# A change to a kernel

A Trainium2 kernel in Tile. Each change is traced through the code before it is run; then its result is given, and at the end why.

## The inputs

From the reference program:

~~~python
D_MODEL = 1024
BATCH = 1
SEQ = 512
DEPTH = 2
RWKV_WIDTH = D_MODEL // 2
RWKV_HEAD_DIM = 64
RWKV_HEADS = RWKV_WIDTH // RWKV_HEAD_DIM
W_LORA = 64
A_LORA = 64
G_LORA = 128
RWKV_PROJ = 3 * RWKV_WIDTH + W_LORA + A_LORA + G_LORA
RWKV_NORM_EPS = 64e-5
POOL_WINDOWS = (2, 4, 8, 16)
POOL_GROUPS = len(POOL_WINDOWS)
POOL_WIDTH = D_MODEL // 2
POOL_GROUP_DIM = POOL_WIDTH // POOL_GROUPS
EVEN_PROJ = RWKV_PROJ + POOL_WIDTH
CONV_CHANNELS = D_MODEL // 2
CONV_WIDTH = 31
RET_WIDTH = D_MODEL // 2
RET_HEAD_DIM = 64
RET_HEADS = RET_WIDTH // RET_HEAD_DIM
RET_CHUNK = 128
ROPE_BASE = 10000.0
ODD_PROJ = 2 * CONV_CHANNELS + 4 * RET_WIDTH
MIX_WIDTH = D_MODEL
MOE_GROUPS = 4
EXPERTS_PER_GROUP = 8
N_EXPERTS = MOE_GROUPS * EXPERTS_PER_GROUP
TOP_K_IN_GROUP = 2
D_EXPERT = 128
ALPHA = (2.0 * DEPTH) ** 0.25
BETA = (8.0 * DEPTH) ** -0.25
LN_EPS = 1e-5
kernel_name = "hybrid_rwkv7_pool_conformer_retention_hmoe"
_first_inputs = setup_inputs
~~~

The reference program's inputs, by name, type and shape:

~~~text
x: float32 [1, 512, 1024]
ev_w_in: float32 [1, 1024, 2304]
ev_mu: float32 [1, 1792]
ev_w0: float32 [1, 512]
ev_w2: float32 [1, 64, 512]
ev_a0: float32 [1, 512]
ev_a2: float32 [1, 64, 512]
ev_g2: float32 [1, 128, 512]
ev_k_k: float32 [1, 512]
ev_k_a: float32 [1, 512]
ev_r_k: float32 [1, 8, 64]
ev_lnx_g: float32 [1, 512]
ev_lnx_b: float32 [1, 512]
ev_pool_w: float32 [1, 4, 128, 128]
ev_pool_scale: float32 [1, 512]
ev_w_out: float32 [1, 1024, 1024]
od_w_in: float32 [1, 1024, 3072]
od_conv_w: float32 [1, 31, 512]
od_conv_b: float32 [1, 512]
od_cln_g: float32 [1, 512]
od_cln_b: float32 [1, 512]
od_gn_g: float32 [1, 512]
od_gn_b: float32 [1, 512]
od_w_out: float32 [1, 1024, 1024]
ln_mix_g: float32 [2, 1024]
ln_mix_b: float32 [2, 1024]
rg_w: float32 [2, 1024, 4]
rg_b: float32 [2, 4]
re_w: float32 [2, 1024, 32]
re_b: float32 [2, 32]
e_w1: float32 [2, 32, 1024, 128]
e_w3: float32 [2, 32, 1024, 128]
e_w2: float32 [2, 32, 128, 1024]
ln_ffn_g: float32 [2, 1024]
ln_ffn_b: float32 [2, 1024]
~~~

## The kernel

This version passes the check below. Parts that the changes do not touch are left out, as marked.

~~~python
import math
from contextlib import ExitStack
import concourse.bass as bass
import concourse.tile as tile
from concourse import mybir
from concourse.masks import make_identity
from concourse._compat import with_exitstack
F32 = mybir.dt.float32
F32R = mybir.dt.float32r
BF16 = mybir.dt.bfloat16
I32 = mybir.dt.int32
AF = mybir.ActivationFunctionType
OP = mybir.AluOpType
AX = mybir.AxisListType
PSUM = bass.MemoryType.PSUM
DRAM = bass.MemoryType.DRAM
D = 1024
S = 512
NT = S // 128
KT = D // 128
ALPHA = 4.0 ** 0.25
LN_EPS = 1e-5
RWKV_EPS = 64e-5
EM05 = math.exp(-0.5)
MANUAL = True
class Flow:
    HOP = {"PE": 0.2, "V": 0.13, "A": 0.2, "G": 0.13, "D": 0.0}
    def __init__(self, nc, slack=0.0, lead=1.1):
        self.nc, self.slack, self.lead = nc, slack, lead
        self.free = {e: 0.0 for e in ("PE", "V", "A", "G", "D")}
        self.made, self.used, self.rings, self.place, self.rooms, self.log = {}, {}, {}, {}, {}, []
        self.version = 0
        self.done = set()
        self.columns, self.warm = {}, {0: False}
        self.pe, self.V, self.A, self.G, self.D = (
            Flow.Engine(self, n, e) for n, e in (("PE", nc.tensor), ("V", nc.vector), ("A", nc.scalar), ("G", nc.gpsimd),
                                                 ("D", nc.sync)))
    class Engine:
        def __init__(self, flow, name, engine):
            self.flow, self.name, self.engine = flow, name, engine
        def __getattr__(self, op):
            f = getattr(self.engine, op)
            def call(*args, **kw):
                r = f(*args, **kw)
                self.flow.note(self.name, op, args, kw, r)
# ... lines 46 to 52 stand in the diff
        if e == "PE":
            n = math.prod(out.shape[1:])
# ... lines 55 to 71 stand in the diff
        out, ins = (kw["out"] if "out" in kw else aps[0]), []
        for v in aps:
            if v is not out:
                ins.append(v)
        t0 = self.free["D" if op == "dma_start" else e]
        for v in ins:
            t0 = max(t0, self.at(v, e))
        k = out.tensor.name
        if k not in self.made:
            n, ring = self.enter(out.tensor)
            bufs = out.tensor.bufs or out.tensor.tag_meta.bufs
            if n >= bufs:
                t0 = max(t0, self.used.get(ring[n - bufs], 0.0) + 0.1)
# ... lines 85 to 91 stand in the diff
        self.made[k] = (ready, d)
        self.used[k] = max(self.used.get(k, 0.0), ready)
        for v in ins:
            k = v.tensor.name
            self.used[k] = max(self.used.get(k, 0.0), t1)
        self.log.append((e, op, t0, t1, r, getattr(self, 'cur', '-')))
    def enter(self, tensor):
        ring = self.rings.setdefault(tensor.tag, [])
        if tensor.name not in self.place:
            self.place[tensor.name] = len(ring)
            ring.append(tensor.name)
        return self.place[tensor.name], ring
    TICK, enough = 3.4133, 3300
    def is_warm(self, k):
        return k > 0 and self.columns.get(k - 1, 0.0) >= self.enough
    def clocked(self, t, c, out, lhs, op):
        passes = 1 if op == "transpose" or lhs.dtype != F32 else 2
        cols = passes * math.prod(out.shape[1:]) * lhs.shape[0] / 128
        left = c
        while left > 1e-9:
            k = int(t / self.TICK + 1e-9)
            rate = 1.0 if self.is_warm(k) else 0.5
            d = min(left / rate, (k + 1) * self.TICK - t)
            self.columns[k] = self.columns.get(k, 0.0) + cols * d * rate / c
            left -= d * rate
            t += d
        return t
    def at(self, v, e):
        t, s = self.made.get(v.tensor.name, (0.0, "D"))
        if s == e:
            return t + (0.0 if e == "PE" else 0.06 if e == "A" else 0.127)
        return t + self.HOP[s] + (0.16 if e == "PE" else 0.0)
    def wait(self, *keys):
        while not set(keys) <= self.done:
            yield None
    def take(self, pool, shape, name, bufs):
        taken = self.rooms.setdefault(name, [])
        while len(taken) >= bufs and not taken[-bufs]:
            yield None
        t = pool.tile(shape, F32, name=name)
        self.enter(t.tensor)
        taken.append(False)
        self.version += 1
        return t, (taken, len(taken) - 1)
    def give(self, room):
        room[0][room[1]] = True
        self.version += 1
    def run(self, streams):
        state = [[g, None] for g in streams]
        for st in state:
            st[1] = next(st[0])
        while state:
            best, moved = None, False
            k, part = divmod(self.free["PE"], self.TICK)
            short = self.columns.get(k, 0.0) < self.enough * self.lead * part / self.TICK
            for st in sorted(state, key=lambda st: not (short and st[0].__name__ == "dense")):
                while st[1] is None:
                    n = len(self.done), self.version
                    try:
                        st[1] = next(st[0])
                    except StopIteration:
                        state.remove(st)
                        moved = True
                        break
                    if st[1] is None and n == (len(self.done), self.version):
                        break
                    moved = True
                if st[1] is None:
                    continue
                e, needs = st[1]
                t = max([self.free[e]] + [self.at(v, e) for v in needs])
                if best is None or t < best[0] - self.slack:
                    best = t, st
            if best is None:
                if not moved:
                    raise RuntimeError("every stream is blocked")
                continue
            st = best[1]
            self.cur = st[0].__name__
            try:
# ... lines 172 to 208 left out
class Kernel:
# ... lines 210 to 230 left out
        self.xp = self.ctx.enter_context(self.tc.tile_pool(name="xp", bufs=1))
# ... lines 232 to 239 left out
    def mixer0(self):
        nc, tc, a = self.nc, self.tc, self.a
        flow = self.flow = Flow(nc)
        V, G, A, PE = flow.V, flow.G, flow.A, flow.pe
# ... lines 244 to 246 left out
        with ctx:
            enter = ctx.enter_context
            sp = enter(tc.tile_pool(name="m0", bufs=1))
# ... lines 250 to 256 left out
            py = enter(tc.tile_pool(name="py", bufs=1, space=PSUM))
# ... lines 258 to 277 left out
                    raws[n] = wp.tile([128, nk, m], F32, name="wr")
                    flow.D.dma_start(raws[n], w[128 * r0:128 * (r0 + nk), c0:c0 + m].rearrange("(k p) c -> p k c", p=128))
            def halve(raw, eng, e):
                hi = wp.tile(list(raw.shape), F32R, name="wh")
                lo = wp.tile(list(raw.shape), F32R, name="wl")
                nk, n = raw.shape[1:]
# ... lines 284 to 342 left out
            bank = lambda pool, shape, name: flow.take(pool, [128] + shape, name, 2)
# ... lines 344 to 351 left out
            def unit(parts):
# ... lines 353 to 356 left out
                for k, (lhs, rhs) in enumerate(parts):
# ... lines 358 to 366 left out
            def dense():
                for n, job in enumerate(jobs):
# ... lines 369 to 376 left out
                    else:
                        left = pT if job[0] == "p" else yT
                        for t, h in tokens(job[2]):
                            ts = slice(128 * t, 128 * t + 128)
                            c = slice(0, 512) if job[2] is not None else slice(512 * h, 512 * h + 512)
                            yield from unit([([q[:, k, ts] if left is pT else q[k][:, ts] for q in left],
                                              [w[:, i, c] for w in wt]) for i, k in enumerate(job[1])])
# ... lines 384 to 386 left out
            def evacuate():
                n, begun = -1, set()
                for job in jobs:
                    if not isinstance(job, int):
                        for t, h in tokens(job[2]):
# ... lines 392 to 394 left out
                            xs = self.x[:, t, 512 * h:512 * h + 512]
                            V.scalar_tensor_tensor(xs, xs, 1.0 if (t, h) in begun else ALPHA, units[n], op0=OP.mult, op1=OP.add)
# ... lines 397 to 431 left out
            def product(needs, shape, f, e):
                ps, room = yield from bank(pm, shape, "pm")
# ... lines 434 to 444 left out
            def prep():
                for i in range(4):
# ... lines 447 to 455 left out
                    flow.give(room)
# ... lines 457 to 462 left out
                    flow.give(room)
# ... lines 464 to 494 left out
                    flow.give(room)
# ... lines 496 to 509 left out
                    flow.give(room)
# ... lines 511 to 516 left out
                    flow.give(room)
# ... lines 518 to 522 left out
            def across(ps, lhsT, rhs, out="p", **kw):
                kw = kw or dict(start=True, stop=True)
                for c in range(4):
                    for s in range(2):
                        for h in range(2):
                            p = h ^ s
                            i, o = (H2[h], H2[p]) if out == "p" else (H2[p], H2[h])
                            mm(ps[h if out == "p" else p][o:o + 64, c], lhsT(c, h, p)[i:i + 64], rhs(c, h, p)[i:i + 64], **kw)
            mk = lambda n: masks[:, n, :].unsqueeze(1).to_broadcast([128, 4, 64])
            idb = self.idc.unsqueeze(1).to_broadcast([128, 4, 64])
            def pair(shape):
                out = []
                for _ in range(2):
                    out.append((yield from bank(pi, shape, "pi")))
                return out
            def solve():
                for i in range(4):
# ... lines 540 to 544 left out
                    by = d["by"] = dp.tile([128, 2, 4, 2, 64], F32, name="by")
# ... lines 546 to 549 left out
                    for h, (ps, room) in enumerate(pss):
# ... lines 551 to 557 left out
                        flow.give(room)
# ... lines 559 to 572 left out
                    for lev in range(1, 6):
                        X = []
                        for g in range(2):
                            ps, room = yield from bank(pi, [4, 64], "pi")
# ... lines 577 to 580 left out
                            flow.give(room)
                            if lev + 2 < 6:
                                level_mask(lev + 2, g, G)
                        for g in range(2):
                            ps, room = yield from bank(pi, [4, 64], "pi")
# ... lines 586 to 593 left out
                            flow.give(room)
                    yield from wait(("side", i))
                    aa, wu = d["aa"], []
                    for h in range(2):
                        ps, room = yield from bank(pi, [4, 2, 64], "pi")
# ... lines 599 to 606 left out
                        flow.give(room)
# ... lines 608 to 614 left out
                    for p, (ps, room) in enumerate(pss):
# ... lines 616 to 619 left out
                        flow.give(room)
# ... lines 621 to 633 left out
                    for p, (ps, room) in enumerate(pss):
                        yield "V", (ps,)
                        V.tensor_tensor(N[:, :, p], ps, pcol[:, :, p:p + 1].to_broadcast([128, 4, 64]), op=OP.mult)
                        flow.give(room)
                    done.add(("in", i))
            def side():
                for i in range(4):
# ... lines 641 to 658 left out
                    flow.give(room)
# ... lines 660 to 663 left out
                    flow.give(room)
# ... lines 665 to 668 left out
                    flow.give(room)
# ... lines 670 to 675 left out
                    for _ in range(2):
                        pss.append((yield from bank(pm, [4, 2, 64], "pm")))
                    yield "PE", (d["kt"], ar)
                    across([ps for ps, _ in pss], lambda c, h, p: k8[:, 2 * c + p], lambda c, h, p: ar[:, :, 2 * c + p])
                    for h, (ps, room) in enumerate(pss):
# ... lines 681 to 684 left out
                        flow.give(room)
# ... lines 686 to 690 left out
                    flow.give(room)
# ... lines 692 to 694 left out
                    flow.give(room)
# ... lines 696 to 699 left out
            def states():
                for i in range(4):
# ... lines 702 to 722 left out
                    for c in range(1, 8):
                        if c < 7:
                            ps, room = yield from bank(pm, [64], "pm")
# ... lines 726 to 730 left out
                            flow.give(room)
# ... lines 732 to 744 left out
            def heads():
                for i in range(4):
# ... lines 747 to 761 left out
                    G.tensor_tensor(rs, rs, self.nhalf.unsqueeze(2).to_broadcast([128, 2, 4]), op=OP.pow)
# ... lines 763 to 779 left out
                    flow.give(room)
# ... lines 781 to 791 left out
            def pools():
                for g in range(4):
# ... lines 794 to 810 left out
                    flow.give(room)
# ... lines 812 to 820 left out
            def room(pool, name):
                def take(shape):
                    t, r = yield from bank(pool, shape, name)
                    return t, lambda: flow.give(r)
# ... lines 825 to 827 left out
    def mixer1(self):
        nc, tc, a, x = self.nc, self.tc, self.a, self.x
        flow = self.flow = Flow(nc)
        V, G, A, PE = flow.V, flow.G, flow.A, flow.pe
        mm = PE.matmul
        ctx = ExitStack()
        with ctx:
            enter = ctx.enter_context
            wp = enter(tc.tile_pool(name="w1", bufs=2))
            bp = enter(tc.tile_pool(name="b1", bufs=2))
            sp = enter(tc.tile_pool(name="m1", bufs=1))
            pp = enter(tc.tile_pool(name="pp1", bufs=2, space=PSUM))
            pt = enter(tc.tile_pool(name="pt1", bufs=2, space=PSUM))
# ... lines 841 to 845 left out
                    ("qkv", 4), ("qkv", 5), ("gr", 0), ("gr", 1), ("oc", 0), ("oc", 1), ("or", 0), ("or", 1)]
            shapes = {"conv": lambda i: (W, 0, KT, ((512 + 128 * i, 128), (128 * i, 128))),
                      "qkv": lambda i: (W, 0, KT, ((1024 + 256 * i, 256),)),
                      "gr": lambda i: (W, 0, KT, ((2560 + 256 * i, 256),)),
                      "oc": lambda h: (Wo, 0, 4, ((512 * h, 512),)),
                      "or": lambda h: (Wo, 4, 4, ((512 * h, 512),))}
            raws, halved = {}, {}
            def fetch(n):
                if n < len(jobs):
                    w, r, nk, cols = shapes[jobs[n][0]](jobs[n][1])
                    raws[n] = wp.tile([128, nk, sum(m for _, m in cols)], F32, name="wr")
                    c0 = 0
                    for c, m in cols:
                        flow.D.dma_start(raws[n][:, :, c0:c0 + m],
                                         w[128 * r:128 * (r + nk), c:c + m].rearrange("(k p) c -> p k c", p=128))
                        c0 += m
            fetch(0)
            vec = sp.tile([128, 36], F32, name="vec1")
            nc.sync.dma_start(vec, a["c_odd"])
            cb, clg, clb, gng, gnb = (vec[:, 4 * i:4 * i + 4] for i in range(5))
            lfg, lfb = vec[:, 20:28], vec[:, 28:36]
            cwr = sp.tile([31, 512], F32, name="cwr")
            nc.sync.dma_start(cwr, a["od_conv_w"][0])
            fetch(1)
            rows = sp.tile([128, 2, D], F32, name="rows", tag="sgr")
            for i, n in enumerate(("ln_ffn_g", "ln_ffn_b")):
                nc.sync.dma_start(rows[:, i], a[n][0].unsqueeze(0).to_broadcast([128, D]))
            cs = sp.tile([128, NT, 2, 32], F32, name="cs")
            nc.sync.dma_start(cs, a["c_rot"])
            dm = sp.tile([128, 8, 128], F32, name="dm")
            nc.sync.dma_start(dm, a["c_decay"])
            xz = sp.tile([128, 4, 128], F32, name="xz")
            nc.sync.dma_start(xz, a["c_xi"])
            ze = sp.tile([128, 12], F32, name="ze")
            nc.sync.dma_start(ze, a["c_zeta"])
            xT = self.x_room()
            acc = [sp.tile([128, S], F32, name=f"acc{i}") for i in range(4)]
            qkv = [sp.tile([128, 3, 512], F32, name=f"qkv{t}") for t in range(NT)]
            cw = sp.tile([128, 4, 31], F32, name="cw")
            mc, mr, us, rn, units, sgr = [], {}, {}, {}, [], []
            done, wait = flow.done, flow.wait
            bank = lambda pool, shape, name: flow.take(pool, [128] + shape, name, 2)
            def weights():
                for n in range(len(jobs)):
                    if n >= 2:
                        yield from wait(("wdone", n - 2))
                    raw = raws.pop(n)
                    hi = wp.tile(list(raw.shape), F32R, name="wh")
                    lo = wp.tile(list(raw.shape), F32R, name="wl")
                    cuts = [slice(0, raw.shape[1] // 2), slice(raw.shape[1] // 2, raw.shape[1])]
                    for k in cuts:
                        yield "A", (raw,)
                        A.copy(hi[:, k], raw[:, k])
                    for i, k in enumerate(cuts):
                        e = "V" if n < 3 and i else "G"
                        yield e, (hi,)
                        (V if e == "V" else G).tensor_tensor(lo[:, k], raw[:, k], hi[:, k].bitcast(F32), op=OP.subtract)
                    halved[n] = hi, lo
                    done.add(("w", n))
                    fetch(n + 2)
            def join(t):
                xs = x[:, t, :]
                st = bp.tile([128, 2, 6], F32, name=f"jst{t}", bufs=1)
                for h in range(2):
                    yield "V", (xs,)
                    V.bn_stats(st[:, h, :], xs[:, 512 * h:512 * h + 512])
                mv = bp.tile([128, 2], F32, name=f"jmv{t}", bufs=1)
                V.bn_aggr(mv, st.rearrange("p a b -> p (a b)"))
                rs = bp.tile([128, 1], F32, name=f"jrs{t}", bufs=1)
                V.tensor_scalar(rs, mv[:, 1:2], LN_EPS, None, op0=OP.add)
                yield "G", (rs,)
                G.tensor_tensor(rs, rs, self.nhalf, op=OP.pow)
                yield "V", (rs,)
                nm = bp.tile([128, 1], F32, name=f"jnm{t}", bufs=1)
                V.scalar_tensor_tensor(nm, mv[:, 0:1], -1.0, rs, op0=OP.mult, op1=OP.mult)
                yield "A", (nm,)
                A.activation(xs, xs, AF.Identity, scale=rs, bias=nm)
                for g in range(2):
                    ps, room = yield from bank(pt, [4, 128], "pt")
                    yield "PE", (xs,)
                    for k in range(4):
                        c = 128 * (4 * g + k)
                        PE.transpose(ps[:, k], x[:, t, c:c + 128], self.ident)
                    xf = bp.tile([128, 4, 128], F32, name="xf")
                    e = "V" if g else "A"
                    yield e, (ps,)
                    for k in range(4):
                        c = 4 * g + k
                        if g:
                            V.tensor_scalar(xf[:, k], ps[:, k], lfg[:, c:c + 1], lfb[:, c:c + 1], op0=OP.mult, op1=OP.add)
                        else:
                            A.activation(xf[:, k], ps[:, k], AF.Identity, scale=lfg[:, c:c + 1], bias=lfb[:, c:c + 1])
                    flow.give(room)
                    ts = slice(128 * t, 128 * t + 128)
                    yield "A", (xf,)
                    A.copy(xT[0][g][:, :, ts], xf)
                    e = "G" if g else "V"
                    yield e, (xT[0][g],)
                    (G if g else V).tensor_tensor(xT[1][g][:, :, ts], xf, xT[0][g][:, :, ts].bitcast(F32), op=OP.subtract)
                done.add(("xT", t))
                if t == NT - 1:
                    done.add("xT")
            def affine():
                yield from wait("xT")
                for t in range(NT):
                    for i, op in enumerate((OP.mult, OP.add)):
                        yield "G", (x, rows)
                        G.tensor_tensor(x[:, t, :], x[:, t, :], rows[:, i], op=op)
                    done.add(("xn", t))
            def kernels():
                ps, room = yield from bank(pt, [4, 31], "pt")
                yield "PE", (cwr,)
                for i in range(4):
                    PE.transpose(ps[:, i, :], cwr[:, 128 * i:128 * i + 128], self.ident[:31, :31])
                yield "V", (ps,)
                V.tensor_copy(cw, ps)
                flow.give(room)
                done.add("cw")
            def taps(ids):
                yield from wait("cw")
                for i in ids:
                    yield from wait(("u", i))
                    u = us[i]
                    yield "V", (u,)
                    V.tensor_scalar(acc[i], u[:, 30:], cw[:, i, 30:31], cb[:, i:i + 1], op0=OP.mult, op1=OP.add)
                    for j in range(30):
                        yield "V", (acc[i],)
                        V.scalar_tensor_tensor(acc[i], u[:, j:j + S], cw[:, i, j:j + 1], acc[i], op0=OP.mult, op1=OP.add)
                    done.add(("conv", i))
            def unit(parts, n=S):
                k0 = len(units)
                if k0 >= 2:
                    yield from wait(("read", k0 - 2))
                ps = None
                for k, (lhs, rhs) in enumerate(parts):
                    yield "PE", (lhs[0], lhs[1], rhs[0], rhs[1])
                    if ps is None:
                        ps = pp.tile([128, n], F32, name="pp")
                        units.append(ps)
                    for p, q in ((0, 0), (0, 1), (1, 0)):
                        mm(ps, lhs[p], rhs[q], start=k == 0 and p + q == 0, stop=k == len(parts) - 1 and p == 1)
                done.add(("unit", k0))
            def dense():
                wts = {}
                for n, (what, i) in enumerate(jobs):
                    yield from wait(("w", n))
                    wt = halved.pop(n)
                    if what == "qkv":
                        for t in range(NT):
                            yield from wait(("xT", t))
                            ts = slice(128 * t, 128 * t + 128)
                            yield from unit([([q[k // 4][:, k % 4, ts] for q in xT], [w[:, k, :] for w in wt]) for k in range(KT)], 256)
                    elif what in ("conv", "gr"):
                        yield from wait("xT")
                        for j in range(2):
                            yield from unit([([w[:, k, 128 * j:128 * j + 128] for w in wt], [q[k // 4][:, k % 4, :] for q in xT])
                                             for k in range(KT)])
                        if (what, i) == ("gr", 1):
                            done.add("x^T")
                    elif what == "oc":
                        for t in range(NT):
                            yield from wait("mc")
                            ts = slice(128 * t, 128 * t + 128)
                            yield from unit([([m[:, k, ts] for m in mc], [w[:, k, :] for w in wt]) for k in range(4)])
                        if i:
                            done.add("room")
                    else:
                        wts[i] = wt
                        if not i:
                            continue
                        for t in range(NT):
                            yield from wait(("mr", t))
                            for h in range(2):
                                yield from unit([([m[:, k] for m in mr[t]], [w[:, k, :] for w in wts[h]]) for k in range(4)])
                            done.add(("mr out", t))
                    done.add(("wdone", n))
            def rotate(ps, dst, t):
                src = ps.rearrange("p (h j e) -> p h j e", h=4, j=2)
                d4 = dst.rearrange("p (h j e) -> p h j e", h=4, j=2)
                cosb = cs[:, t, 0].unsqueeze(1).to_broadcast([128, 4, 32])
                sinb = cs[:, t, 1].unsqueeze(1).to_broadcast([128, 4, 32])
                tmp = bp.tile([128, 4, 2, 32], F32, name="rot")
# ... lines 1028 to 1034 left out
            def evacuate():
                n = 0
                for what, i in jobs:
                    if what == "or" and not i:
                        continue
                    for j in range({"qkv": 4, "conv": 2, "gr": 2, "oc": 4, "or": 8}[what]):
# ... lines 1041 to 1051 left out
                        elif what == "conv":
                            if not j:
# ... lines 1054 to 1056 left out
                                u = us[i] = bp.tile([128, 30 + S], F32, name="u")
# ... lines 1058 to 1071 left out
                        else:
# ... lines 1073 to 1075 left out
                            xs = x[:, t, 512 * h:512 * h + 512]
                            V.scalar_tensor_tensor(xs, xs, ALPHA if what == "oc" else 1.0, ps, op0=OP.mult, op1=OP.add)
# ... lines 1078 to 1081 left out
            def conv_norm():
                yield from wait(*(("conv", i) for i in range(4)))
                for t in range(NT):
                    ts = slice(128 * t, 128 * t + 128)
                    ps, room = yield from bank(pt, [512], "pt")
# ... lines 1087 to 1090 left out
                    st = bp.tile([128, 6], F32, name="cst")
                    V.bn_stats(st, ps)
                    mv = bp.tile([128, 2], F32, name="cmv")
                    V.bn_aggr(mv, st)
                    rs = bp.tile([128, 1], F32, name="crs")
                    V.tensor_scalar(rs, mv[:, 1:2], LN_EPS, None, op0=OP.add)
                    yield "G", (rs,)
                    G.tensor_tensor(rs, rs, self.nhalf, op=OP.pow)
                    yield "V", (rs,)
                    cn = bp.tile([128, 4, 128], F32, name="cn")
                    V.tensor_scalar(cn.rearrange("p i c -> p (i c)"), ps, mv[:, 0:1], rs, op0=OP.subtract, op1=OP.mult)
                    flow.give(room)
                    ps, room = yield from bank(pt, [4, 128], "pt")
# ... lines 1104 to 1109 left out
                    flow.give(room)
# ... lines 1111 to 1117 left out
                    (V if e == "V" else G).tensor_tensor(mc[1][:, i], acc[i], mc[0][:, i].bitcast(F32), op=OP.subtract)
                done.add("mc")
            def retention():
                R = None
                dmh = dm.rearrange("p (i g) t -> p g i t", g=2)
                for n in range(NT):
                    yield from wait(("qkv", n))
                    q, k, v = (qkv[n][:, j] for j in range(3))
                    qT = bp.tile([128, 4, 128], F32, name="qT")
                    kT = bp.tile([128, 4, 128], F32, name="kT")
                    ps, room = yield from bank(pt, [4, 128], "pt")
# ... lines 1129 to 1133 left out
                    if n:
                        yield "V", (ps,)
                        qx = bp.tile([128, 4, 128], F32, name="qx")
                        V.tensor_tensor(qx, ps, xz, op=OP.mult)
                    flow.give(room)
                    ps, room = yield from bank(pt, [4, 128], "pt")
# ... lines 1140 to 1144 left out
                    flow.give(room)
                    if n < NT - 1:
                        yield "G", (k,)
                        kz = bp.tile([128, 8, 64], F32, name="kz")
# ... lines 1149 to 1151 left out
                    for g in range(2):
                        pss.append((yield from bank(ps_, [4, 128], "ps")))
# ... lines 1154 to 1159 left out
                    for g in range(2):
                        yield "V", (pss[g][0],)
                        sc = bp.tile([128, 4, 128], F32, name="sc")
                        V.tensor_tensor(sc, pss[g][0], dmh[:, g], op=OP.mult)
                        flow.give(pss[g][1])
# ... lines 1165 to 1176 left out
                    if n < NT - 1:
                        pk, room = yield from bank(ps_, [4, 64], "ps")
# ... lines 1179 to 1183 left out
                        Rn = bp.tile([128, 4, 64], F32, name="R")
# ... lines 1185 to 1189 left out
                        flow.give(room)
# ... lines 1191 to 1193 left out
                    st = bp.tile([128, 8, 6], F32, name="rst")
                    mv = bp.tile([128, 8, 2], F32, name="rmv")
# ... lines 1196 to 1202 left out
                    rs = bp.tile([128, 8], F32, name="rrs")
                    V.tensor_scalar(rs, mv[:, :, 1], LN_EPS, None, op0=OP.add)
                    yield "G", (rs,)
                    G.tensor_tensor(rs, rs, self.nhalf.to_broadcast([128, 8]), op=OP.pow)
                    rn[n] = bp.tile([128, 4, 2, 64], F32, name="rn")
# ... lines 1208 to 1215 left out
            def ret_norm():
                for n in range(NT):
# ... lines 1218 to 1221 left out
                    ps, room = yield from bank(pt, [4, 128], "pt")
# ... lines 1223 to 1227 left out
                    yr = bp.tile([128, 4, 128], F32, name="yr", bufs=1)
                    for i in range(4):
                        A.activation(yr[:, i], ps[:, i], AF.Identity, scale=gng[:, i:i + 1], bias=gnb[:, i:i + 1])
                    flow.give(room)
                    yield "V", (yr,)
                    V.tensor_tensor(yr, yr, sgr[0][:, :, ts], op=OP.mult)
                    mr[n] = [bp.tile([128, 4, 128], F32R, name=f"mr{j}") for j in range(2)]
# ... lines 1235 to 1239 left out
            def room(pool, name):
                def take(shape):
                    t, r = yield from bank(pool, shape, name)
                    return t, lambda: flow.give(r)
                return take
            begin = self.start(1, flow, bp, room(pt, "pt"), room(ps_, "ps"))
            flow.run([*(join(t) for t in range(NT)), *begin, ret_norm(), conv_norm(), retention(), evacuate(), kernels(), taps((0, 2)), taps((1, 3)), weights(),
                      affine(), dense()])
    def moments(self, pool, x):
# ... lines 1249 to 1256 left out
        nc.gpsimd.tensor_tensor(rs, rs, self.nhalf, op=OP.pow)
# ... lines 1258 to 1272 left out
    def start(self, L, flow, pool, turn, sums):
        a, x = self.a, self.x
        V, G, A, PE = flow.V, flow.G, flow.A, flow.pe
# ... lines 1276 to 1278 left out
        def ready():
            yield from wait("room")
            st["xt"] = self.xp.tile([128, 2, KT, 128], F32, name="x1")
            w13 = self.xp.tile([128, KT, 2, 128], F32, name="x2")
# ... lines 1283 to 1298 left out
            ps, give = yield from sums([2, 36])
# ... lines 1300 to 1310 left out
            give()
            done.add("router")
        def norms(t):
            yield from wait(("x", t))
            xs = x[:, t, :]
            ms = pool.tile([128, 2, 6], F32, name=f"lst{t}")
            for h in range(2):
                yield "V", (xs,)
                V.bn_stats(ms[:, h, :], xs[:, 512 * h:512 * h + 512])
# ... lines 1320 to 1324 left out
            G.tensor_tensor(rs, rs, self.nhalf, op=OP.pow)
# ... lines 1326 to 1332 left out
            A.activation(xs, xs, AF.Identity, scale=rs, bias=nm)
            A.dma_start(self.xd[128 * t:128 * t + 128, :], xs)
        def logits(t):
# ... lines 1336 to 1339 left out
            for g in range(2):
                ps, give = yield from turn([4, 128])
# ... lines 1342 to 1347 left out
                give()
            done.add(("turned", t))
            ps, give = yield from sums([36])
# ... lines 1351 to 1356 left out
            give()
# ... lines 1358 to 1362 left out
    def moe(self, L, last):
        nc, tc, a, x = self.nc, self.tc, self.a, self.x
        V, G, A = nc.vector, nc.gpsimd, nc.scalar
        mm = nc.tensor.matmul
        ctx = ExitStack()
        with ctx:
            enter = ctx.enter_context
            sp = enter(tc.tile_pool(name="e", bufs=1))
            bp = enter(tc.tile_pool(name="eb", bufs=2))
# ... lines 1372 to 1374 left out
            pt = enter(tc.tile_pool(name="pt", bufs=2, space=PSUM))
# ... lines 1376 to 1387 left out
            rows = [r[:, D * i:D * i + D] for r in room for i in range(2)]
# ... lines 1389 to 1391 left out
            def load_rows(i):
                n = ("ln_mix_g", "ln_mix_b", "ln_ffn_g", "ln_ffn_b")[i]
                nc.sync.dma_start(rows[i], a[n][L].unsqueeze(0).to_broadcast([128, D]))
# ... lines 1395 to 1406 left out
            def small(name, *shape, dt=F32):
                return sp.tile([128] + list(shape), dt, name=name)
# ... lines 1409 to 1451 left out
            def digits(c, w0, w1, oh, dst):
                n, m = w1 - w0, oh.shape[-1]
# ... lines 1454 to 1463 left out
            def slots(dst, p):
                n = dst.shape[-1]
# ... lines 1466 to 1470 left out
            def table(dst, oh, src, w0, w1, parts=2):
                m = oh.shape[-1]
# ... lines 1473 to 1529 left out
            def columns(xrows, xt=None, groups=(0, 1)):
                xt = xt or bp.tile([128, KT, 128], F32, name="xt")
                for g in groups:
                    ps = pt.tile([128, 4, 128], F32, name="pt")
# ... lines 1534 to 1543 left out
            def hidden(xt, ws, gate):
# ... lines 1545 to 1548 left out
                hs = bp.tile([128, 128], F32, name="hs")
# ... lines 1550 to 1552 left out
            def down(hs):
                ps = ph.tile([128, 128], F32, name="pth", tag="ph")
                nc.tensor.transpose(ps, hs, self.ident)
                hT = bp.tile([128, 128], F32, name="hT")
                A.copy(hT, ps)
                return hT
            def outputs(hT, ws):
                yh = bp.tile([128, D], F32R, name="yh", bufs=4)
                yl = bp.tile([128, D], F32R, name="yl", bufs=4)
                for half in range(2):
                    ps = py.tile([128, 512], F32, name="py")
                    h = slice(512 * half, 512 * half + 512)
# ... lines 1565 to 1568 left out
            def places(tok):
                P = bp.tile([128, S], F32R, name="P", bufs=4)
                V.tensor_scalar(P, it, tok, None, op0=OP.is_equal)
                return P
            def combine(parts, t, half, scale, total=None):
                ps = pr.tile([128, 512], F32, name="pcm", tag="pr")
                ops = [(P, y) for P, ys in parts for y in ys]
                for n, (P, y) in enumerate(ops):
                    mm(ps, P[:, 128 * t:128 * t + 128], y[:, 512 * half:512 * half + 512],
                       start=n == 0, stop=n == len(ops) - 1)
                xs = x[:, t, 512 * half:512 * half + 512]
                V.scalar_tensor_tensor(xs, xs, scale, ps, op0=OP.mult, op1=OP.add, accum_out=total)
# ... lines 1581 to 1616 left out
                yield
                V.tensor_tensor(ob, ob, pf, op=OP.add)
                yield
                V.tensor_scalar(pf, pf, 0.0, None, op0=OP.is_gt)
                V.tensor_tensor(ob, ob, pf, op=OP.mult)
                yield
                V.tensor_scalar(ob, ob, -1.0, None, op0=OP.add)
                V.tensor_scalar(pq, pi, 31, None, op0=OP.bitwise_and)
                yield
                V.tensor_copy(pf, pq)
                slots(poh[..., :32], pf)
                yield
                i32 = i64[:, :32]
                slots(tmp, ob)
                eo = ev
                for c in range(2):
                    digits(c, 0, 5, tmp, eo)
                    yield
                to = pr.tile([128, 5, 8], F32, name="pro", tag="pr")
                yield from table(to, poh[..., :32], eo, 0, 5, 4)
                xo, ko = tokens("io", to, 8)
                go = small("go", 8)
                V.tensor_reduce(go, to[:, 2:5].rearrange("p w e -> p e w"), axis=AX.X, op=OP.add)
                yield
                be = small("be", 32, 32)
                V.tensor_tensor(be, inc.unsqueeze(1).to_broadcast([128, 32, 32]),
                                i32.unsqueeze(2).to_broadcast([128, 32, 32]), op=OP.is_le)
                bf = small("bf", 32)
                V.tensor_reduce(bf, be, axis=AX.X, op=OP.add)
                yield
                V.tensor_scalar(bf, bf, 31.0, None, op0=OP.min)
                bi = small("bi", 32, dt=I32)
                V.tensor_copy(bi, bf)
                yield
                ovf.update(xo=xo, ko=ko, go=go, bi=bi, tot=tot)
            def block_expert(n):
                return nc.values_load(ovf["bi"][0:1, n:n + 1], engines=[mybir.EngineType.SP], min_val=0, max_val=31)
            self.mark('exp')
            todo, parts, ovf = [], [], {}
            more = overflow()
            def some(n):
                for _ in range(n):
                    if todo:
                        combine(*todo.pop(0))
                    if p >= 4:
                        next(more, None)
            xt = columns(xg[0])
            for p in range(16):
                ws, wq = wq[:2], wq[2:]
                hs = hidden(xt, ws, gs[:, p:p + 1])
                if p + NG < 16:
                    fetch(p + NG, xi[:, p + NG:p + NG + 1])
                P = places(tk[:, p:p + 1])
                if p < 2:
                    for t in (2 * p, 2 * p + 1):
                        G.tensor_tensor(x[:, t, :], x[:, t, :], rows[0], op=OP.mult)
                        G.tensor_tensor(x[:, t, :], x[:, t, :], rows[1], op=OP.add)
                if p < 15:
                    xt = columns(xg[(p + 1) % NG], None, (0,))
                some(1)
                hT = down(hs)
                if p < 15:
                    columns(xg[(p + 1) % NG], xt, (1,))
                some(3)
                parts.append((P, outputs(hT, ws)))
                wq += [load_expert(e) for e in (2 * p + 7, 2 * p + 8) if e < 32]
                if len(parts) == 2:
                    todo += [(parts, t, h, 1.0 if p > 1 else ALPHA) for t in range(NT) for h in range(2)]
                    parts0, parts = parts, []
            xo, ko, go, bi, tot = (ovf[n] for n in ("xo", "ko", "go", "bi", "tot"))
            wq = [load_expert(block_expert(n)) for n in range(4)]
            fetch(0, xo[:, 0:1])
            while todo and not last:
                combine(*todo.pop(0))
            manual.close()
            def finish(t, sums):
                xs = x[:, t]
                nm, ss, rs = (bp.tile([128, 1], F32, name=n) for n in ("fnm", "fss", "frs"))
                V.scalar_tensor_tensor(nm, sums[:, 0:1], sums[:, 1:2], mean, op0=OP.add, op1=OP.mult)
                A.activation(bp.tile([128, D], F32, name="fsq", bufs=1), xs, AF.Square, bias=nm, accum_out=ss)
# ... lines 1697 to 1707 stand in the diff
                    V.scalar_tensor_tensor(xs, xs, nm, rows[2], op0=OP.add, op1=OP.mult)
                    yield
                    cut = (0, 512, D) if t == 3 else (0, D)
                    for c0, c1 in zip(cut, cut[1:]):
                        V.scalar_tensor_tensor(xs[:, c0:c1], xs[:, c0:c1], rs, rows[3][:, c0:c1], op0=OP.mult, op1=OP.add)
                        nc.sync.dma_start(self.out[0, 128 * t:128 * t + 128, c0:c1], xs[:, c0:c1])
# ... lines 1714 to 1720 stand in the diff
                    if steps:
                        g = steps.pop(0)
                        if next(g, 0) is None:
                            steps.append(g)
                while steps:
                    g = steps.pop(0)
                    if next(g, 0) is None:
                        steps.append(g)
            if last:
                mean = small("mean", 1)
                V.memset(mean, -1.0 / D)
            self.mark('ovf')
            nov = nc.values_load(tot[0:1, 0:1], min_val=0, max_val=28)
            with tc.If(nov > 0) as some_more:
                xt = columns(xg[0])
                P = places(ko[:, 0:1])
                hs = hidden(xt, wq, go[:, 0:1])
                early = 2 if last else NT
                for job in todo[:1]:
                    combine(*job)
                hT = down(hs)
                for job in todo[1:2 * early]:
                    combine(*job)
                more = [(P, outputs(hT, wq))]
                quads = nc.values_load(tot[0:1, 1:2], min_val=0, max_val=7)
                with tc.If(quads > 1):
                    xc = small("xc", 1, dt=I32)
                    kc = small("kc", 1)
                    gt = small("gt", 1)
                    ec = small("ec", 4, dt=I32)
                    with tc.For_i(1, quads, 1) as i:
                        V.tensor_copy(xc, xo[:, bass.ds(i, 1)])
                        V.tensor_copy(kc, ko[:, bass.ds(i, 1)])
                        V.tensor_copy(gt, go[:, bass.ds(i, 1)])
                        V.tensor_copy(ec, bi.rearrange("p (q j) -> p q j", j=4)[:, bass.ds(i, 1)].rearrange("p o j -> p (o j)"))
                        fetch(0, xc)
                        for j in range(4):
                            e = nc.values_load(ec[0:1, j:j + 1], engines=[mybir.EngineType.SP], min_val=0, max_val=31)
                            self.load_expert(L, e, wq[j], nc.sync.dma_start)
                        quad = [(places(kc), outputs(down(hidden(columns(xg[0]), wq, gt)), wq))]
                        for t in range(NT):
                            for half in range(2):
                                combine(quad, t, half, 1.0)
                rest([more if t < early or not last else parts0 + more for t in range(NT)])
            if last:
                with some_more.Else():
                    rest([parts0] * NT)
def constants():
    import numpy as np
    c = {}
    s = np.arange(64)[:, None]
    t = np.arange(64)[None, :]
    m = np.zeros((8, 64, 64), np.float32)
    m[0] = (s // 2 == t // 2) & (s < t)
    for lev in range(1, 6):
        b = 1 << lev
        m[lev] = (s // (2 * b) == t // (2 * b)) & (s // b < t // b)
    m[6] = s < t
    m[7] = s <= t
    c["c_masks"] = np.concatenate([m, m], 1).transpose(1, 0, 2).copy()
    inv = np.zeros((4, 16), np.float32)
    for g in range(4):
        inv[g] = 1.0 / np.minimum(np.arange(16) + 1, 2 << g)
    c["c_invc"] = np.broadcast_to(inv, (128, 4, 16)).copy()
    c["c_id64"] = np.tile(np.eye(64, dtype=np.float32), (2, 1))
    p = np.arange(128)
    half = 32
    inv = 10000.0 ** (-np.arange(half, dtype=np.float32) / np.float32(half))
    ang = np.arange(S, dtype=np.float32)[:, None] * inv.astype(np.float32)[None, :]
    rot = np.stack([np.cos(ang), np.sin(ang)], 1).astype(np.float32)
    c["c_rot"] = rot.reshape(NT, 128, 2, half).transpose(1, 0, 2, 3).copy()
    lgm = np.log1p(-np.exp2(-5.0 - np.arange(8)))
    i = np.arange(128)
    dd = i[None, :] - i[:, None]
    dec = np.where(dd[None] >= 0, np.exp(np.maximum(dd, 0)[None] * lgm[:, None, None]), 0.0) * 0.125
    c["c_decay"] = dec.transpose(1, 0, 2).astype(np.float32).copy()
    xi = np.exp((i + 1.0)[None, :] * lgm[:, None]).reshape(4, 2, 128)
    c["c_xi"] = np.repeat(xi.transpose(1, 0, 2), 64, axis=0).astype(np.float32).copy()
    ze = np.zeros((128, 12), np.float64)
    ze[:, :8] = np.exp((127.0 - i)[:, None] * lgm[None, :]) * 0.125
# ... lines 1801 to 1840 left out
def kernel(**inputs):
# ... lines 1842 to 1848 left out
    for name, v in {**inputs, **constants(), **layouts(inputs)}.items():
        v = _np.ascontiguousarray(v)
        arrays[f"in_{name}_dram"] = v
        aps[name] = nc.dram_tensor(f"in_{name}_dram", v.shape, _mybir.dt.from_np(v.dtype), kind="ExternalInput").ap()
# ... lines 1853 to 1857 left out
~~~

## The check

Each version is built for the chip and then run in the instruction-level simulator with its race detector on. The run must end, and the outputs must be finite and agree with the reference within bounds. A version can fail by a data race, a semaphore race, a deadlock, NaN or inf, wrong values, a read of memory that it has not written, or a refusal by the build. The simulator fills memory that was never written with NaN and refuses most reads of bytes that still belong to an earlier tile. Tile gives a tile its slot at its first write; tiles of one tag take their slots in the order in which the code first writes them, while other ready work may be reordered; a deadlock over slots is found when the kernel is built. The race detector takes semaphore waits and drains, with what follows from them, as order. Queue order serves between TensorE's matmuls and transposes, except in the row-tile case below; on another engine it does not order a compute instruction's write after an earlier compute instruction's read, whatever the distance. It also counts as data races, when nothing orders them, two engines on one PSUM bank and 32-partition quadrant, reads included; two matmuls from different row tiles of one tiling mode into one bank and quadrant; and two Pool instructions in which different Q7 cores both read or both write the same 16 partitions, the cores being counted from each operand's start partition. A wait on an engine's compute instruction covers its earlier compute instructions. Most reads of SBUF or PSUM bytes last written under another tensor's name are refused, padding included.

## Change 1, to the kernel above

~~~diff
--- before.py
+++ after.py
@@ -46,7 +46,7 @@
                 return r
             return call
     @staticmethod
-    def cost(e, op, out, ins):
+    def cost(e, op, out, ins, alu=None):
         n = max(math.prod(t.shape[1:]) for t in (out, *ins))
         if e == "D":
             return math.prod(out.shape) * 4 / 355e3
@@ -55,17 +55,21 @@
             if op == "transpose":
                 return 0.107
             if ins[0].dtype == F32:
-                return max(0.027 + n / 1200, 0.08) if ins[0].shape[0] <= 64 and out.shape[0] <= 64 else n / 600
+                narrow = ins[0].shape[0] <= 64 and out.shape[0] <= 64
+                return max(n / 1200, 0.064) if narrow else max(n / 600, 0.137)
             return n / 2330
+        scalars = any(math.prod(t.shape[1:]) == 1 for t in ins) and n > 1
         if e == "V":
             if op == "reciprocal":
                 return 0.066 + 0.0063 * n
             fast = op in ("tensor_scalar", "tensor_copy") and ins[0].space == bass.MemoryType.SB
-            return 0.066 + n / (1700 if fast else 960)
+            return (0.126 if scalars else 0.066) + n / (1700 if fast else 960)
         if e == "A":
-            return (0.2 if len(ins) > 1 else 0.06) + n / 1200
+            return (0.24 if len(ins) > 1 else 0.14 if scalars else 0.07) + n / 1170
         if op == "memset":
             return n / 1150
+        if alu == OP.pow:
+            return 0.3 + 0.165 * n
         return 0.07 + n / (445 if op == "tensor_tensor" else 1050)
     def note(self, e, op, args, kw, r):
         aps = [v for v in (*args, *kw.values()) if isinstance(v, bass.AP)]
@@ -85,7 +89,7 @@
         else:
             t0 = max(t0, self.used.get(k, 0.0) if not (e == "PE" and k in self.made) else 0.0)
         d = "D" if op == "dma_start" else e
-        c = self.cost(d, op, out, ins)
+        c = self.cost(d, op, out, ins, kw.get("op"))
         t1 = self.clocked(t0, c, out, ins[0], op) if e == "PE" else t0 + c
         self.free[d] = t1
         ready = t1 + (2.0 if d == "D" else 0.0)
@@ -1697,11 +1701,11 @@
                 yield
                 V.tensor_scalar(rs, ss, 1.0 / D, LN_EPS, op0=OP.mult, op1=OP.add)
                 G.tensor_tensor(rs, rs, self.nhalf, op=OP.pow)
-                if t < 2:
+                if not t:
                     V.tensor_tensor(nm, nm, rs, op=OP.mult)
                     A.activation(xs, xs, AF.Identity, scale=rs, bias=nm)
                     yield
-                    (V if t else G).tensor_tensor(xs, xs, rows[2], op=OP.mult)
+                    G.tensor_tensor(xs, xs, rows[2], op=OP.mult)
                     G.tensor_tensor(xs, xs, rows[3], op=OP.add)
                     nc.sync.dma_start(self.out[0, 128 * t:128 * t + 128, :], xs)
                 else:
@@ -1714,7 +1718,7 @@
             def rest(parts):
                 sums = [bp.tile([128, 2], F32, name=f"fsum{t}") for t in range(NT)]
                 ends, steps = [], []
-                for n, (t, half) in enumerate(((0, 0), (1, 0), (0, 1), (1, 1), (2, 0), (2, 1), (3, 0), (3, 1))):
+                for n, (t, half) in enumerate(((0, 0), (0, 1), (1, 0), (1, 1), (2, 0), (2, 1), (3, 0), (3, 1))):
                     combine(parts[t], t, half, 1.0, sums[t][:, half:half + 1] if last else None)
                     if last and half:
                         steps.append(finish(t, sums[t]))
~~~

### Trace

1. The diff, hunk by hunk.
   - `cost` gains a parameter `alu=None`.
   - Cost numbers change for narrow and wide F32 matmuls, for V with `scalars`, for every A operation, and for `alu == OP.pow`. These are Python floats only.
   - `note` passes `kw.get("op")` as a fifth argument.
   - `finish`: `if t < 2` becomes `if not t`, and `(V if t else G)` becomes `G`. This touches `xs`, `nm`, `rs`, `rows[2]`, `rows[3]` and `self.out`.
   - `rest`: the order of the first four `(t, half)` pairs becomes (0,0), (0,1), (1,0), (1,1). This touches tag `pr` PSUM tiles, `sums`, and the tags `fnm`, `fss`, `frs`, `fsq`.

2. Does the new `cost` run without a Python error? `scalars = any(math.prod(t.shape[1:]) == 1 for t in ins) and n > 1` needs shapes only. `ins` may be empty for memset: `any` of nothing is False, and `n` still comes from `out`. `ins[0]` is read in the V branch only when `op` is `tensor_scalar` or `tensor_copy`, as before. In `note`, `self.cost(d, op, out, ins, kw.get("op"))` uses the plain dictionary `kw`. `cost` is a staticmethod, so five positional arguments fit `(e, op, out, ins, alu=None)`. `OP` is a module global. The `ins[0].shape[0]` read was already present. This closes without a fault.

3. What does the model alter in the kernel? `self.free`, `made` and `used` feed `run`, which chooses which stream to emit next. The instruction order in the two mixers therefore changes, and the pages of hand-placed yields have to hold under any interleaving. Data order is protected by Tile, which records reads and writes as they are traced. The semantic orders have to come from explicit keys.

4. Question: can a different interleaving make a reader come before its writer in trace order? In mixer1, `weights` does `halved[n] = hi, lo` then `done.add(("w", n))`, and `dense` starts with `yield from wait(("w", n))`. `taps` waits on `("u", i)`, set by the evacuation; `conv_norm` waits on all `("conv", i)`; `retention` waits on `("qkv", n)`; `dense` for `oc` waits on `"mc"`, and for `or` on `("mr", t)`. `affine` waits on `"xT"` before multiplying `x`, and marks `("xn", t)`. The printed producer–consumer pairs are keyed by name rather than by time. The hidden bodies cannot be checked.

5. Question: can the slots deadlock under another order? `take` makes a stream yield None while `taken[-bufs]` is not given back, so a third tile of a two-buffer tag is not made before the first one's last reader has been emitted.
   For units, `if k0 >= 2: yield from wait(("read", k0 - 2))` does the same with `pp` bufs=2: unit 0 takes slot 0, unit 1 slot 1, unit 2 waits for ("read", 0).
   Weights: `if n >= 2: yield from wait(("wdone", n - 2))`, with `wh`/`wl` two slots each. At n=0 and n=1 there is no wait; n=2 waits for wdone 0. `fetch(n + 2)` writes `wr` into the slot of raw n, whose readers have been emitted just before.

6. Untagged-by-room SBUF rings with bufs=2 are the weaker part: `xf` in `join`. Four `join(t)` streams run together. Each `xf` is made after taking a `pt` room. The room is given back right after the four writes, yet `xf` is read later, by `A.copy(xT[0][g]...)` and then by the subtract after `yield e, (xT[0][g],)`. Could a third `xf` be written first while two older ones still have unemitted reads? Suppose join 0 and join 1 each hold an `xf` and have yielded before their reads, and join 2 takes the room that was given. It then writes a third `xf` into join 0's slot, and join 0's reads are emitted afterwards.
   A release depends on all accessors of the old tile, the later reads included. The third write waits for join 0's copy, which stands later on the same queue if the write is on A. `note` models this with `t0 = max(t0, self.used.get(ring[n - bufs], 0.0) + 0.1)`, which covers emitted uses only. So the hazard is real in form.

7. Does the new timing reach it? `run` picks the stream with the least start time. For join 2 to write its `xf`, it needs the transposes' inputs from `A.activation(xs...)`, then four transposes, before the evacuation of four ops. The old A cost per activation with pointer operands was `0.2 + 128/1200` = 0.307; the new one is `0.24 + 128/1170` = 0.349. The old V cost was `0.066 + 0.133` = 0.199, and is now 0.259 because of the scalar columns.
   A waiting `A.copy` needs only `made` of `xf` and the A queue. On equal `free["A"]`, ties keep the earlier stream, since a later one must be smaller: `t < best[0] - self.slack`. The list places join 0 first in `[*(join(t) ...)]`. Once `xf` is ready, an older join has the lower start, so its reads tend to be emitted before join 2's evacuation. The shift is upward for all joins alike, and the pow costs 0.465 instead of about 0.072, also alike. The printed costs do not show an inversion.

8. Several other two-slot tiles are each made by one stream: `qT`, `kT`, `sc`, `qx` and `rn` in `retention`; `cst`, `cmv`, `cn` in `conv_norm`. `rn` crosses into `ret_norm`, and its guarding lines are left out. `u` is made in `evacuate` and read by `taps`; its guard may lie in the omitted lines before `u = us[i] = ...`. With `taps((0, 2))` and `taps((1, 3))`, the third `u` needs conv 0 finished. Those lines are not printed.

9. PSUM across rooms: bank sharing between engines is handled by Tile's bank-level dependencies, and each tile has its own bank. Two row tiles into one bank are at issue for `across`: `mm(ps[h if out == "p" else p][o:o + 64, c], lhsT(...)[i:i + 64], ...)`. With `out == "p"` the tile is `ps[h]` and the rows come from `H2[h]`; otherwise the tile is `ps[p]` and the rows from `H2[p]`. Each bank is therefore fed from one row tile within a call. The diff does not alter this, and a reused bank has its reader and release in between.

10. `finish` for t=1 under the new code. It takes the `else` branch: `V.scalar_tensor_tensor(xs, xs, nm, rows[2], op0=OP.add, op1=OP.mult)` gives (x − mean)·g, where `nm` is (sum0+sum1)·(−1/D). Then `(xs*rs + rows[3])` gives (x−mean)·rs·g + b. In the first branch nm·rs is used as bias: x·rs + nm·rs, then ·g, +b. The values are the same.
    `cut = (0, 512, D) if t == 3 else (0, D)` gives one DMA of 1024 columns for t=1, covering the whole row block. For t=0, `G` multiplies as it did before, since `(V if 0 else G)` was G. All operands are in SBUF, so GpSimd is legal.

11. The order in `rest`. `combine(parts[t], t, half, 1.0, sums[t][:, half:half+1])` writes column half of `sums[t]`. `finish` is appended only at half=1, so `sums[0]` is full after (0,1) and `sums[1]` after (1,1). All eight pairs are still present once each.
    `combine` in the If-branch ran `todo[1:2 * early]`: with early=2, jobs 0..3, that is t=0,1 with halves 0,1. The parts for t<2 are then `more` and for t≥2 `parts0 + more`, unchanged. In Else, `rest([parts0] * NT)` has no early jobs.

12. Deadlock over `fnm`, `fss`, `frs` with two slots and `fsq` with one. Before, finish(0) was appended at n=2 and finish(1) at n=3; now at n=1 and n=3. After each trip, one step is popped and advanced, then put back. Each `finish` allocates its three tiles at its first step, and it needs at most two live.
    n=1: f0 step 1. n=2: f0 step 2 (Square→rs, pow, then t=0 to its yield). n=3: f0 may end, or it goes behind f1. n=5 adds f2 and n=7 adds f3.
    f0 has about three advances (yield, yield, end). Its last advance falls at n=3: pop f0, G multiply, add, DMA. f0 ends before f1 begins at n=4. f1: n=4, then n=5 puts f2 behind it, and the pop takes f1. n=6 starts f2, with f0's slot free. n=7 advances f1 to its end or to a later step. f3 starts after f2's next turn, when f1 has been advanced. Spreading f0 earlier only lowers the number live at once.

13. `rs` read before written, or stale `nm`? In the t=1 path `nm` is not overwritten, and is read by the Square bias and by V. `rs` comes from G's pow on a V-written tile, and Tile adds the waits. The DMA source `xs` is in SBUF, with its last writer on V.

14. Weighing. The arithmetic and order changes at the tail hold, with every block written once. The remaining risk is the re-timed interleaving: a fault there would appear as a slot deadlock at build through `xf`, `u` or `rn`. The riskiest new access is a third `xf` write ahead of an older read, which the stream ordering and `best` selection keep behind. The forecast is a pass, with deadlock as the alternative.

Verdict before the run: it passes the check (chance of passing: 83 in 100).

### Result

The version deadlocked.

~~~text
DeadlockException: Deadlock detected!
Tile xf_6130 (needed by I-6135, InstTensorScalarPtr from kernel.py::44) is waiting for a slot of tag 'xf' (without tag= or offset=, a tile's tag is its name) of pool 'b1' (bufs=2); all of that tag's slots are held by xf_6103, xf_6119.
Tile wr_6182 (needed by I-6183, InstDMACopy from kernel.py::44) is waiting for a slot of tag 'wr' (without tag= or offset=, a tile's tag is its name) of pool 'w1' (bufs=2); all of that tag's slots are held by wr_6012, wr_6018.
Tile x2_8057 (needed by I-8398, InstDMACopy from kernel.py::1273) is waiting for a slot of tag 'x2' (without tag= or offset=, a tile's tag is its name) of pool 'xp' (bufs=1); all of that tag's slots are held by x2_6034.
Tile pt_6158 (needed by I-6159, InstMatmult from kernel.py::44) is waiting for a slot of tag 'pt' (without tag= or offset=, a tile's tag is its name) of pool 'pt1' (bufs=2); all of that tag's slots are held by pt_6125, pt_6143.
If the tiles on a line above must be live at the same time, raise bufs= for their tag or give some of them another tag.
  line 1858, in kernel: with _tile.TileContext(nc) as tc:
~~~

## Trying a fix

Step 6 names it: `xf_6130`, whose first write I-6135 is V's scaling at `g = 1`, precedes a pending read of `xf_6103` or `xf_6119`. Step 7 wrongly excluded that interleaving; changed costs likely caused it. Creation must wait for the older reads; a room supplies that without space.

~~~diff
--- before.py
+++ after.py
@@ -931,5 +931,5 @@
                         c = 128 * (4 * g + k)
                         PE.transpose(ps[:, k], x[:, t, c:c + 128], self.ident)
-                    xf = bp.tile([128, 4, 128], F32, name="xf")
+                    xf, held = yield from bank(bp, [4, 128], "xf")
                     e = "V" if g else "A"
                     yield e, (ps,)
@@ -947,4 +947,5 @@
                     yield e, (xT[0][g],)
                     (G if g else V).tensor_tensor(xT[1][g][:, :, ts], xf, xT[0][g][:, :, ts].bitcast(F32), op=OP.subtract)
+                    flow.give(held)
                 done.add(("xT", t))
                 if t == NT - 1:
~~~

At most two `xf` tiles can now lack an emitted last read, so a third write always follows both reads of a released one. A stream waiting for `xf` holds a `pt` room, but an `xf` holder already has its `pt` and takes nothing more, so no cycle forms. Space is unchanged. The other lines of the message should follow from the blocked queue. Another order-dependent slip in left-out lines is the main risk. Chance of passing: 82 in 100.

The patched version passed the check.

The run confirms the repair under this one order; the patched version was not run on a chip. The patch cures the fault for the check and keeps all of change 1. It gives up a little freedom: a stream waiting for `xf` keeps its `pt` room. "Creation must wait for the older reads" is too strong: it is the first write that waits, and only for the tile whose slot it takes. No other printed place shows the slip.

## Why change 1 failed

The rule that decides the case: a tile gets its slot at its first write, and tiles of one tag are first written in code order, as the check states. So no read of the tile whose slot it takes may be held behind that write; emitting every such read first is enough. Before the change only the emission order that the old `cost` numbers produced protected the unguarded `xf` line; the `xf` room now does so under any costs.

On a chip. The build stops while the instructions are being ordered, so no program exists and nothing reaches a chip.

The trace in hindsight. Step 7 went wrong. Step 6 had the mechanism, and step 7 dismissed it with "The printed costs do not show an inversion", after weighing only `A.copy` against an A evacuation and leaning on list order for ties.

It never followed `e = "V" if g else "A"` against `e = "G" if g else "V"`. A g = 1 evacuation needs only `ps` from the PE. The g = 0 subtract on the same V queue needs `xT[0][g]`, which comes after the copy on A, by the new formula 0.07 + 512/1170 = 0.508. The evacuation can so be the earlier candidate, and the list order does not decide.

"The shift is upward for all joins alike" also fails as an argument: the V evacuation rises by 0.06 per operation, the A one by about 0.043, the copy by about 0.02, and the `pow` by about 0.39. Unequal shifts can change which stream comes first.

Step 14 repeats the false claim of step 7, that the stream ordering and `best` selection keep a third `xf` write behind an older read; no key or room held an `xf` slot.

To carry over. When a change alters the cost numbers that order several generators' emissions, check for each tag shared by those streams that a key or room holds its slot until the last read is emitted; a room returned for the PSUM source does not guard the SBUF copy.
